# A change to a kernel

A Trainium2 kernel in raw Bass. Each change is traced through the code before it is run; then its result is given, and at the end why.

## The inputs

From the reference program:

~~~python
D_MODEL = 1024
BATCH = 1
SEQ = 256
DEPTH = 2
D_FF = 3 * D_MODEL
FFN_CONV = 3
N_BRANCH = 3
LRU_WIDTH = D_MODEL // 2
LRU_BLOCKS = 8
LRU_BLOCK_DIM = LRU_WIDTH // LRU_BLOCKS
LRU_CONV = 4
LRU_C = 8.0
DIFF_HEADS = 4
DIFF_HEAD_DIM = D_MODEL // 16
DIFF_WIDTH = DIFF_HEADS * 2 * DIFF_HEAD_DIM
ROT_DIM = DIFF_HEAD_DIM // 4
ROPE_THETA = 500000.0
Q_BLOCK = 128
RWKV_HEAD_DIM = 64
RWKV_WIDTH = D_MODEL // 2
RWKV_HEADS = RWKV_WIDTH // RWKV_HEAD_DIM
DECAY_LORA = 64
AAA_LORA = 64
GATE_LORA = 128
MV_LORA = 32
RWKV_COLS = 3 * RWKV_WIDTH + DECAY_LORA + AAA_LORA + GATE_LORA
NORM_EPS = 1e-6
SUBLN_EPS = 1e-5
GN_EPS = 64e-5
O_LX = N_BRANCH * D_MODEL
O_LY = O_LX + LRU_WIDTH
O_Q = O_LY + LRU_WIDTH
O_K = O_Q + DIFF_WIDTH
O_V = O_K + DIFF_WIDTH
O_RW = O_V + DIFF_WIDTH
IN_COLS = O_RW + RWKV_COLS
kernel_name = "hybrid_rglru_diffattn_rwkv7_adaln_block"
~~~

The reference program's inputs, by name, type and shape:

~~~text
x: float32 [1, 256, 1024]
c: float32 [1, 1024]
positions: int32 [1, 256]
w_mod: float32 [2, 1024, 6144]
b_mod: float32 [2, 6144]
norm1_g: float32 [2, 1024]
norm2_g: float32 [2, 1024]
final_g: float32 [1024]
w_in: float32 [2, 1024, 7424]
w_merge_a: float32 [2, 512, 1024]
w_merge_b: float32 [2, 512, 1024]
w_merge_c: float32 [2, 512, 1024]
w_out: float32 [2, 1024, 1024]
lru_conv_w: float32 [2, 4, 512]
lru_conv_b: float32 [2, 512]
lru_wa: float32 [2, 8, 64, 64]
lru_ba: float32 [2, 8, 64]
lru_wx: float32 [2, 8, 64, 64]
lru_bx: float32 [2, 8, 64]
lru_lambda: float32 [2, 512]
diff_lq1: float32 [2, 64]
diff_lk1: float32 [2, 64]
diff_lq2: float32 [2, 64]
diff_lk2: float32 [2, 64]
diff_subln_g: float32 [2, 128]
rwkv_mu: float32 [2, 1792]
rwkv_w0: float32 [2, 512]
rwkv_w2: float32 [2, 64, 512]
rwkv_a0: float32 [2, 512]
rwkv_a2: float32 [2, 64, 512]
rwkv_g2: float32 [2, 128, 512]
rwkv_kk: float32 [2, 512]
rwkv_ka: float32 [2, 512]
rwkv_rk: float32 [2, 8, 64]
rwkv_lnx_g: float32 [2, 512]
rwkv_lnx_b: float32 [2, 512]
rwkv_v0: float32 [1, 512]
rwkv_v1: float32 [1, 1024, 32]
rwkv_v2: float32 [1, 32, 512]
rwkv_vmu: float32 [1, 32]
ffn_up: float32 [2, 1024, 6144]
ffn_conv_w: float32 [2, 3, 6144]
ffn_conv_b: float32 [2, 6144]
ffn_down: float32 [2, 3072, 1024]
~~~

## The kernel

This version passes the check below. Parts that the changes do not touch are left out, as marked.

~~~python
import math
from contextlib import ExitStack
import numpy as np
import concourse.bass as bass
from concourse import mybir
ALU = mybir.AluOpType
ACT = mybir.ActivationFunctionType
F32 = mybir.dt.float32
F32R = mybir.dt.float32r
I32 = mybir.dt.int32
AX_X = mybir.AxisListType.X
P = 128
D = 1024
S = 256
L = 2
KT = D // P
W = 512
WT = W // P
FT = 3 * D // P
CH = 64
NCH = S // CH
RW, LR, AT, GA, OU, UP, DN, PAIRS = 0, 7, 11, 17, 35, 39, 63, 75
EARLY = 10
MLP = PAIRS - UP
FIRST = 16
SLOTS = 4
PAIR = 2048
_NAMES = [("n1g", 8), ("n2g", 8), ("bmod", 48), ("mu", 14), ("w0", 4), ("a0", 4), ("v0", 4), ("ba", 4), ("bx", 4),
          ("kk", 4), ("ka", 4), ("rk", 4), ("lng", 4), ("lnb", 4), ("vmu", 1), ("sub", 1), ("cw", 16), ("cb", 4),
          ("lam", 4), ("fw", 144), ("fb", 48), ("fg", 8), ("cc", 8)]
COL, NP = {}, 0
# ... lines 32 to 34 left out
(IDENT, BLOCKS, M_LOW, M_UP, M_UPI, M_L1, M_U1, M_U2, M_U4, M_U8, M_U16, M_U32, ROT) = range(13)
NMAT = 13
NEG0 = NMAT * P
RESET = NEG0 + 256
FREQ = RESET + 256
NC_ = FREQ + 1
WL, WG, WA, WX = 0, 512, 1024, 1536
SQ2PI = 2.0 * math.pi
MAGIC = 1.5 * 2.0 ** 23
# ... lines 44 to 46 left out
PI_IN = 3.1415925
EM05 = math.exp(-0.5)
def lambda_init(l):
    return 0.8 - 0.6 * math.exp(-0.3 * l)
def gate_at(k):
    return GA + k if k < EARLY else GA + k + 4
def merge_at(p):
    return GA + EARLY + p if p < 4 else GA + 12 + p
MERGES = {merge_at(p): p for p in range(6)}
def banks_of(g):
    l, k = divmod(g, PAIRS)
    if k in MERGES:
        return [(2 * MERGES[k]) % 4, (2 * MERGES[k] + 1) % 4]
    return [g % 4]
def _emptied():
    count, out = [0] * 4, []
    for g in range(L * PAIRS):
        out.append(list(count))
        if not DN <= g % PAIRS < PAIRS - 4:
            for b in banks_of(g):
                count[b] += 1
    return out
EMPTIED = _emptied()
FILL = [16, 16, 16, 8, 8, 8, 8, 8, 8, 8, 7, 7, 7, 7, 7, 7, 7, 7]
FILLED = np.cumsum(FILL) // 16
SCORES = [(0, 0, 0, 4), (0, 1, 0, 4), (1, 0, 0, 2), (1, 1, 0, 2), (1, 0, 2, 2), (1, 1, 2, 2)]
SCORE_BANK = [6, 7, 4, 5, 6, 7]
LEVELS = [M_U2, M_U4, M_U8, M_U16, M_U32]
def solve_steps():
    steps = [("ak", 0, 0, 4), ("ak", 1, 0, 5), ("n", 0, 0, 6), ("n", 1, 0, 7), ("nt", 0, 0, 4), ("nt", 1, 0, 5)]
    other = 6
    for v in range(len(LEVELS)):
        for kind in ("m", "x", "xt"):
            if kind == "xt" and v == len(LEVELS) - 1:
                continue
            for par in (0, 1):
                steps.append((kind, par, v, other + par))
            other = 10 - other
    return steps
STEPS = solve_steps()
NSTEP = len(STEPS)
def step_no(kind, par, v):
    return next(i for i, s in enumerate(STEPS) if s[:3] == (kind, par, v))
def trunk_kernel(nc, wmain, wmod, small, v1v2, params, consts, lqk, x_t, positions, y_t):
    ctx = ExitStack()
    with ctx:
        def sb(name, shape, dt=F32):
            return ctx.enter_context(nc.sbuf_tensor(name, shape, dt))
        def sem(name):
            return ctx.enter_context(nc.semaphore(name))
        X = sb("X", [P, KT, S])
        H = sb("H", [P, KT, S])
# ... lines 99 to 101 left out
        C = sb("C", [P, NC_])
        PR = sb("PR", [P, L, NP])
        PH = sb("PH", [P, L, 20])
        SW = sb("SW", [P, 2048])
        COS = sb("COS", [P, S])
        SIN = sb("SIN", [P, S])
        at_g = nc.sbuf_base
        G = sb("G", [P, FT, S])
        at_r = nc.sbuf_base
        R = sb("R", [P, 24, S])
        at_k = nc.sbuf_base + WT * S * 4
        ZS = sb("ZS", [P, 12, S])
        AB = sb("AB", [P, WT, S])
        KK = sb("KK", [P, WT, S])
        GG = sb("GG", [P, WT, S])
        BON = sb("BON", [P, WT, S])
        E = sb("E", [P, WT, S])
        WY = sb("WY", [P, 2, W])
        at_y = nc.sbuf_base
        YA = sb("YA", [P, WT, S])
        YB = sb("YB", [P, WT, S])
        at_tk = nc.sbuf_base
        TK = sb("TK", [P, 16, S])
        WH = nc.alloc_sbuf_tensor_at("WH", [P, 2, PAIR], F32R, offset=at_k)
        WLO = nc.alloc_sbuf_tensor_at("WLO", [P, 2, PAIR], F32R, offset=at_k + 16 * S * 4)
        HH = nc.alloc_sbuf_tensor_at("HH", [P, KT, S], F32R, offset=at_y)
        HL = nc.alloc_sbuf_tensor_at("HL", [P, KT, S], F32R, offset=at_tk + 8 * S * 4)
        GH = nc.alloc_sbuf_tensor_at("GH", [P, FT, S], F32R, offset=at_g)
        GL = nc.alloc_sbuf_tensor_at("GL", [P, FT, S], F32R, offset=at_r)
        RT = sb("RT", [P, S])
# ... lines 132 to 137 left out
        MIDS, GF, MX, LSUM = 24, 40, 52, 60
        FH = 68
        ps = ctx.enter_context(nc.psum_tensor("ps", [P, 8, 512], F32))
        V_, K_, R_ = ZS[:, 0:4, :], ZS[:, 4:8, :], ZS[:, 8:12, :]
        LD, CUM = G[:, 14:18, :], G[:, 18:22, :]
        V1 = G[:, 22, :].rearrange("p (k m) -> p k m", k=KT)
        V2 = YB[:, 0:2, :].rearrange("p a b -> p (a b)")
        ZX, XC, LRA, LRI = TK[:, 0:4, :], TK[:, 4:8, :], TK[:, 8:12, :], TK[:, 12:16, :]
        QK, VR = R[:, 0:8, :], R[:, 8:12, :]
        VF = R[:, 0:4, :]
        AVT = R[:, 12:16, :].rearrange("p a b -> p (a b)").rearrange("p (t w) -> p t w", t=2)
        S0 = R[:, 16:20, :].rearrange("p a b -> p (a b)").rearrange("p (c h k) -> p c h k", c=2, h=4)
        S1 = TK[:, 8:16, :].rearrange("p (c h) k -> p c h k", c=2)
        PT = R[:, 0:8, :].rearrange("p (t h) q -> p t h q", t=2)
        def tok(i):
            return TK[:, 4 * i:4 * i + 4, :].rearrange("p a b -> p (a b)").rearrange("p (t w) -> p t w", t=2)
        AT_, BT_, KT_, VT_ = tok(0), tok(1), tok(2), tok(3)
        def mats(a, b):
            return R[:, a:b, :].rearrange("p a b -> p (a b)").rearrange("p (g j s) -> p g j s", j=4, s=P)
        TTm, Nm, Tm, Mm = mats(0, 8), mats(8, 12), mats(12, 16), mats(16, 20)
# ... lines 158 to 160 left out
        GM = [ge[:, 0], ge[:, 1], ga[:, 0]]
        ST = ga[:, 1]
        UB = TK[:, 0:4, :].rearrange("p (u t) s -> p u t s", u=2)
        TP = TK[:, 4:6, :]
        def first_blocks(g):
            buf, i = ((G, g), (R, g - 3), (TK, g - 6))[(g >= 3) + (g >= 6)]
            return buf[:, 8 * i:8 * i + 8, :].rearrange("p (n a) b -> p n (a b)", n=2)
        def mat(i):
            return C[:, i * P:(i + 1) * P]
        def col(l, name, i=0, n=1):
            return PR[:, l, COL[name] + i:COL[name] + i + n]
        def flat(ap):
            return ap.rearrange("p a b -> p (a b)")
        def over(ap, n):
            return ap.unsqueeze(1).broadcast_to([ap.shape[0], n, ap.shape[1]])
        def along(ap, n):
            return ap.unsqueeze(2).broadcast_to([ap.shape[0], ap.shape[1], n])
        def quad(b):
            return ps[:, b, :].rearrange("p (j s) -> p j s", j=4)
        def duo(b):
            return ps[:, b, :].rearrange("p (t s) -> p t s", t=2)
        s_w = [sem(f"pair_landed{i}") for i in range(SLOTS)]
        s_m = [sem(f"mod_block_landed{i}") for i in range(2)]
# ... lines 184 to 188 left out
        bank_free = [sem(f"bank_free{i}") for i in range(4)]
# ... lines 190 to 194 left out
        step = sem("dve_step")
# ... lines 196 to 206 left out
        ya_ready = sem("ya_ready")
# ... lines 208 to 215 left out
        t_mm, t_ev, t_init, w1_mm, w1_ev = (sem("solve_products"), sem("solve_read"), sem("solve_begun"),
                                            sem("akv_summed"), sem("akv_ready"))
# ... lines 218 to 220 left out
                                                     sem("state_ready"), sem("out_summed"), sem("out_ready"))
        gn_mm, gn_c, gn_sq, gn_rt, yc_ready = (sem("norm_summed"), sem("centred"), sem("centred_squared"),
                                               sem("norm_rooted"), sem("yc_ready"))
        gn_inv = sem("norm_inverse_root")
        mg_ready = sem("merged_ready")
        cv_step = sem("first_taps_done")
        u_begun, cv_done, gl_done, g_ready = sem("conv_begun"), sem("conv_done"), sem("gelu_done"), sem("hidden_split")
        hi_ready, lo_ready, half_done = sem("weights_high_ready"), sem("weights_low_ready"), sem("half_pair_done")
        hh_ready, hl_ready, g_prod, gh_ready = (sem("input_high_ready"), sem("input_low_ready"), sem("hidden_multiplied"),
                                                sem("hidden_high_ready"))
        n_step, n_astep = [0], [0]
        def tick(n):
            n[0] += 1
            return 1
        block = ctx.enter_context(nc.Block())
        @block.sync
        def _(sp):
# ... lines 238 to 243 left out
            sp.dma_start(E[:, 0:2, :].rearrange("p a b -> p (a b)"), lqk.partition_broadcast(P)).then_inc(s_par, 16)
            sp.dma_start(YA[:, 0, :].bitcast(I32), positions.partition_broadcast(P)).then_inc(s_par, 16)
            def pair(g):
                if g >= PAIRS and g < PAIRS + SLOTS:
                    sp.wait_ge(lo_ready, 2 * (g - UP - SLOTS + 1))
                elif g >= SLOTS:
                    sp.wait_ge(pair_done, g - SLOTS + 1)
                sp.dma_start(ring[:, g % SLOTS, :], wmain[g]).then_inc(s_w[g % SLOTS], 16)
# ... lines 252 to 281 left out
        def _(pool):
            pool.memset(SW[:, WA:WA + 2 * W], 0.0).then_inc(bd_zero, 1)
            pool.memset(sm[:, ONE1:ONE1 + 1], 1.0).then_inc(bd_zero, 1)
            pool.memset(sm[:, EPS6:EPS6 + 1], 1e-6).then_inc(bd_zero, 1)
            pool.memset(sm[:, EPS5:EPS5 + 1], 1e-5).then_inc(bd_zero, 1)
            pool.memset(sm[:, EPSG:EPSG + 1], 64e-5).then_inc(bd_zero, 1)
            pool.memset(ones[:, :], 1.0).then_inc(bd_zero, 1)
            def mod_blocks(a, b):
                for n in range(a, b):
                    if n >= FIRST + 2:
                        pool.wait_ge(mod_used, n - 1)
                    pool.dma_start(mring[:, n % 2, :], wmod[n]).then_inc(s_m[n % 2], 16)
            for l in range(L):
                m0 = FIRST + 48 * l
                mod_blocks(m0 + 2 * l, m0 + 18)
                for tt in range(2):
                    if tt:
                        mod_blocks(m0 + 18, m0 + 26)
                    base = NSTEP * (2 * l + tt)
                    for par in range(2):
                        pool.wait_ge(t_ev, base + step_no("n", par, 0) + 1)
                        if tt:
                            pool.wait_ge(t_mm, base + step_no("n", par, 0) + 1)
                        pool.tensor_tensor(Tm[:, par], Nm[:, par], over(mat(M_L1), 4), ALU.mult).then_inc(t_init, 1)
                        pool.wait_ge(t_init, 6 * (2 * l + tt) + 3 * par + 1)
                        pool.tensor_tensor(Tm[:, par], Tm[:, par], over(mat(IDENT), 4), ALU.add).then_inc(t_init, 1)
                        pool.wait_ge(t_ev, base + step_no("nt", par, 0) + 1)
                        pool.tensor_tensor(TTm[:, 2 * tt + par], TTm[:, 2 * tt + par], over(mat(IDENT), 4),
                                           ALU.add).then_inc(t_init, 1)
                mod_blocks(m0 + 26, m0 + 32)
                pool.wait_ge(zy_ev, 4 * (l + 1))
                pool.wait_ge(yb_ready, 2 * (l + 1))
                for c in range(3):
                    gf = sm[:, GF:GF + 12].rearrange("p (j c) -> p j c", c=3)[:, :, c]
                    pool.tensor_tensor(GM[c], along(gf, P), over(mat(BLOCKS), 4), ALU.mult).then_inc(gm_ready, 1)
                for n in range(8):
                    m = 2 * (n % 4)
                    br = 1 + n // 4
                    g = PAIRS * l + merge_at(2 + n // 2)
                    b = banks_of(g)[n % 2]
                    pool.wait_ge(bank_free[b], EMPTIED[g][b] + 1)
                    if n >= 4:
                        pool.wait_ge(mg_ready, 8 * l + n - 3)
                    pool.tensor_tensor(G[:, m:m + 2, :], G[:, m:m + 2, :], G[:, 8 * br + m:8 * br + m + 2, :],
                                       ALU.add).then_inc(mg_ready, 1)
                if l == 0:
                    mod_blocks(48, 66)
        @block.scalar
        def _(act):
            A = nc.scalar.activation
# ... lines 332 to 334 left out
            def squares(n):
                for m in range(KT):
                    if n:
                        g = PAIRS * ((n - 1) // 2) + (OU if n % 2 else PAIRS - 4) + m // 2
                        act.wait_ge(bank_free[g % 4], EMPTIED[g][g % 4] + 1)
                    if m == 0 and n:
                        act.wait_ge(pair_done, PAIRS * ((n - 1) // 2) + (OU + 4 if n % 2 else PAIRS))
# ... lines 342 to 348 left out
            def shifts(n, u):
                for m in range(KT):
                    act.wait_ge(h_pre, 8 * n + m + 1)
                    if m == 0:
                        act.wait_ge(mod_ready, u + 1)
                    if n % 2:
                        if m == 0:
                            act.wait_ge(pair_done, PAIRS * (n // 2) + OU)
                        A(HH[:, m, :], H[:, m, :], ACT.Identity, bias=mod[:, u, m:m + 1]).then_inc(hh_ready, 1)
                    A(H[:, m, :], H[:, m, :], ACT.Identity, bias=mod[:, u, m:m + 1]).then_inc(h_ready, 1)
            def evac(l, k, out, func=ACT.Identity, scale=1.0):
                g = PAIRS * l + k
                act.wait_ge(pair_done, g + 1)
                return A(out, duo(g % 4), func, scale=scale).then_inc(bank_free[g % 4], 1)
            for l in range(L):
# ... lines 364 to 436 left out
                gates_out = [0]
                def gates(point):
                    done = int(FILLED[point]) if point < len(FILL) else (EARLY if point == 99 else 12)
                    while gates_out[0] < done:
                        k = gates_out[0]
                        g = PAIRS * l + gate_at(k)
                        act.wait_ge(pair_done, g + 1)
                        if k == 0:
                            act.wait_ge(feat, 4 * (l + 1))
                        A(G[:, 2 * k:2 * k + 2, :], duo(g % 4), ACT.Tanh, scale=0.5).then_inc(bank_free[g % 4], 1)
                        gates_out[0] += 1
                gates(0)
# ... lines 449 to 452 left out
                act.wait_ge(lq_ready, l + 1)
                A(LRA, LRA, ACT.Sqrt, scale=-1.0).then_inc(lq_rt, 1)
                for tt in range(2):
                    gates(2 + tt)
                    act.wait_ge(mx_ready, 2 * l + tt + 1)
                    sc = S0 if tt == 0 else S1
                    for c in range(2):
                        for h in range(4):
                            A(sc[:, c, h, :], sc[:, c, h, :], ACT.Exp, scale=0.125, bias=sm[:, MX + 4 * c + h:MX + 4 * c + h + 1],
                              accum_out=sm[:, LSUM + 4 * c + h:LSUM + 4 * c + h + 1]).then_inc(p_exp, 1)
                gates(4)
                for n, (kt, qt) in enumerate(((0, 0), (0, 1), (1, 1))):
                    act.wait_ge(pt_mm, 3 * l + n + 1)
                    A(PT[:, kt, :, qt * P:(qt + 1) * P], quad(4 + n), ACT.Copy).then_inc(pt_ev, 1)
                gates(5)
                for n, b in enumerate((7, 4)):
# ... lines 469 to 473 left out
                for n in range(2):
                    act.wait_ge(astep, n_astep[0] - 1 + n)
                    A(E[:, 2 * n:2 * n + 2, :], E[:, 2 * n:2 * n + 2, :], ACT.Exp, scale=-0.5).then_inc(as_rt, 1)
                gates(6)
                for n in range(8):
                    act.wait_ge(tk_mm, 8 * l + n + 1)
                    if n == 0:
                        act.wait_ge(ya_ready, 4 * (l + 1))
                        act.wait_ge(pt_mm, 3 * (l + 1))
                    A(tok(n // 2)[:, n % 2, :], ps[:, 4 + n % 4, :], ACT.Copy).then_inc(tk_ev, 1)
                gates(7)
                for tt in range(2):
                    act.wait_ge(w1_mm, 2 * l + tt + 1)
                    A(WY[:, tt, :], ps[:, 6, :], ACT.Copy).then_inc(w1_ev, 1)
                    for v in range(5):
                        gates(8 + 5 * tt + v)
                for n in range(4):
                    act.wait_ge(zy_mm, 4 * l + n + 1)
                    if n < 2:
                        A(KK[:, :, n * P:(n + 1) * P], quad(4 + n), ACT.Copy).then_inc(zy_ev, 1)
                    else:
                        A(WY[:, n - 2, :], ps[:, 4 + n, :], ACT.Copy).then_inc(zy_ev, 1)
                gates(99)
                for tt in range(2):
                    act.wait_ge(o_mm, 2 * l + tt + 1)
                    A(AB[:, :, tt * P:(tt + 1) * P], quad(6 + tt), ACT.Copy).then_inc(o_ev, 1)
                act.wait_ge(gn_c, 2 * l + 2)
                A(E[:, :, :], AB[:, :, :], ACT.Square).then_inc(gn_sq, 1)
                for b in range(2):
                    act.wait_ge(gn_mm, 4 * l + 3 + b)
                    A(E[:, 2 * b:2 * b + 2, :], duo(6 + b), ACT.Ln, scale=1.0 / 64, bias=sm[:, EPSG:EPSG + 1]).then_inc(gn_rt, 1)
                for b in range(2):
                    act.wait_ge(gn_rt, 2 * l + 1 + b)
# ... lines 507 to 509 left out
                def high(i, n, early=False):
                    b = (g0 + n) % 4
                    act.wait_ge(s_w[b], i * 16 + 16 * ((g0 + n) // 4 + 1))
                    for h in range(2):
                        part = slice(h * D, h * D + D)
                        if early:
                            act.wait_ge(pair_done, PAIRS * l + OU)
                        elif h == 0:
                            act.wait_ge(half_done, i * 4 + (MLP * l + n - 1))
                        else:
                            act.wait_ge(pair_done, i * 4 + (g0 + n - 1))
                        A(WH[:, n % 2, part], ring[:, b, part], ACT.Copy).then_inc(hi_ready, 1)
# ... lines 522 to 525 left out
                def begin(i, q, first=False):
                    b = (g0 + q) % 4
                    act.wait_ge(pair_done, i * 4 + (g0 + q + 1))
                    if not (first and q < 2):
                        act.wait_ge(g_prod, i * 4 + (FT * l + q - 1))
                    for t in range(2):
                        j = i * 4 + (q + FT * t)
                        A(UB[:, q % 2, t, :], duo(b)[:, t, :], ACT.Identity, scale=PR[:, l, bass.ds(j + (COL["fw"] + 96), 1)],
                          bias=PR[:, l, bass.ds(j + COL["fb"], 1)]).then_inc(u_begun, 1)
                def gelu(i, q):
                    act.wait_ge(cv_done, i * 4 + (FT * l + q + 1))
                    A(UB[:, q % 2, 0, :], UB[:, q % 2, 0, :], ACT.Gelu_apprx_tanh).then_inc(gl_done, 1)
                def hidden_high(i, q):
                    act.wait_ge(g_prod, i * 4 + (FT * l + q + 1))
                    A(GH[:, bass.ds(i * 4 + q, 1), :], TP[:, q % 2:q % 2 + 1, :], ACT.Copy).then_inc(gh_ready, 1)
                def act_tile(i, q, first=False):
                    high(i, q + 2)
                    begin(i, q, first)
                    if not (first and q < 1):
                        gelu(i, q - 1)
                    if not (first and q < 2):
                        hidden_high(i, q - 2)
# ... lines 548 to 562 left out
        def _(dve):
            V = nc.vector
            def after():
                dve.wait_ge(step, n_step[0])
# ... lines 567 to 640 left out
            def mod_vector(u):
                dve.wait_ge(mod_mm, u + 1)
                lay = 0 if u < 6 else 1
                V.tensor_tensor(mod[:, u, :], ps[:, 7, 0:8], col(lay, "bmod", 8 * (u % 6), 8), ALU.add).then_inc(mod_ready, 1)
            def mod_unit(u):
                for kt in range(8):
                    mod_block(8 * u + kt)
                mod_vector(u)
# ... lines 649 to 651 left out
            def mod_beside(n):
                for _ in range(n):
                    mod_block(beside[0])
                    beside[0] += 1
            def norm(n, gain, u):
                if u is None:
                    A_ = gain
                else:
                    dve.wait_ge(mod_ready, u + 1)
                    V.scalar_tensor_tensor(Acol[:, :], mod[:, u, :], 1.0, gain, ALU.add, ALU.mult).then_inc(step, tick(n_step))
                    A_ = Acol
                    after()
                dve.wait_ge(x_rt, n + 1)
                for m in range(KT):
                    V.scalar_tensor_tensor(H[:, m, :], X[:, m, :], A_[:, m:m + 1], RT[:, :], ALU.mult, ALU.mult).then_inc(h_pre, 1)
            def shift(src, dst, n, l, mu, out=None):
                V.tensor_tensor(dst[:, :, 1:S], src[:, :, 0:S - 1], src[:, :, 1:S], ALU.subtract).then_inc(step, tick(n_step))
                V.tensor_scalar(dst[:, :, 0:1], src[:, :, 0:1], -1.0, None, ALU.mult).then_inc(step, tick(n_step))
                after()
                for j in range(n):
                    i = V.scalar_tensor_tensor(dst[:, j, :], dst[:, j, :], col(l, "mu", mu + j), src[:, j, :], ALU.mult, ALU.add)
                    if out is None:
                        i.then_inc(step, tick(n_step))
                    else:
                        i.then_inc(out, 1)
            for l in range(L):
# ... lines 678 to 843 left out
                for k in (LR + 2, LR + 3):
                    g = PAIRS * l + k
                    dve.wait_ge(bank_free[g % 4], EMPTIED[g][g % 4] + 1)
                for j in range(4):
                    V.tensor_tensor(YA[:, j, :], YA[:, j, :], ZX[:, j, :], ALU.mult).then_inc(ya_ready, 1)
                read_scores(1)
                mod_beside(2)
# ... lines 851 to 854 left out
                    V.scalar_tensor_tensor(YB[:, 2 * n:2 * n + 2, :], duo(b), sm[:, SUBG + l:SUBG + l + 1], e,
                                           ALU.mult, ALU.mult).then_inc(yb_ready, 1)
                mod_vector(6 * l + 3)
                for tt in range(2):
                    base = NSTEP * (2 * l + tt)
                    if tt:
                        mod_vector(6 * l + 4)
                    for n, (kind, par, v, b) in enumerate(STEPS):
                        dve.wait_ge(t_mm, base + n + 1)
                        if kind == "ak":
                            V.tensor_tensor(Mm[:, par], quad(b), over(mat(M_UP), 4), ALU.mult).then_inc(t_ev, 1)
                        elif kind == "n":
                            V.tensor_tensor(Nm[:, par], quad(b), over(mat(M_LOW), 4), ALU.mult).then_inc(t_ev, 1)
                        elif kind == "nt":
                            V.tensor_tensor(TTm[:, 2 * tt + par], quad(b), over(mat(M_U1), 4), ALU.mult).then_inc(t_ev, 1)
                        elif kind == "m":
                            V.tensor_tensor(Mm[:, par], quad(b), over(mat(LEVELS[v]), 4), ALU.mult).then_inc(t_ev, 1)
                        elif kind == "x":
                            T_ = TTm[:, 2 * tt + par]
                            V.tensor_tensor(T_, T_, quad(b), ALU.add).then_inc(t_ev, 1)
                            if par == 1 and v:
                                mod_beside(2)
                        else:
                            T_ = Tm[:, par]
                            V.tensor_tensor(T_, T_, quad(b), ALU.add).then_inc(t_ev, 1)
                for n in range(8):
                    dst = (RKm if n % 2 == 0 else RBm)[:, n // 2]
                    dve.wait_ge(rb_mm, 8 * l + n + 1)
                    V.tensor_tensor(dst, quad(4 + n % 4), over(mat(M_UPI), 4), ALU.mult).then_inc(rb_ev, 1)
                for c in range(NCH):
                    tt, rows = c // 2, slice(64 * (c % 2), 64 * (c % 2) + 64)
# ... lines 886 to 888 left out
                    if c < NCH - 1:
                        dve.wait_ge(s_mm, 3 * l + c + 1)
                        dve.wait_ge(gm_ready, 3 * l + c + 1)
                        if c == 0:
                            V.tensor_tensor(ST, quad(5), GM[c], ALU.mult).then_inc(st_ready, 1)
                        else:
                            dve.wait_ge(st_ready, 3 * l + c)
                            V.tensor_tensor(ST, ST, quad(5), ALU.add).then_inc(step, tick(n_step))
                            after()
                            V.tensor_tensor(ST, ST, GM[c], ALU.mult).then_inc(st_ready, 1)
                def gated(p):
                    br, half = p // 2, p % 2
                    g = PAIRS * l + merge_at(p)
                    dve.wait_ge(pair_done, g + 1)
                    for i, b in enumerate(banks_of(g)):
                        m = 4 * half + 2 * i
                        gate = G[:, 8 * br + m:8 * br + m + 2, :]
                        V.scalar_tensor_tensor(gate, gate, 1.0, duo(b), ALU.add, ALU.mult).then_inc(bank_free[b], 1)
                def gates_in(a, b):
                    for k in range(a, b):
                        g = PAIRS * l + gate_at(k)
                        dve.wait_ge(bank_free[g % 4], EMPTIED[g][g % 4] + 1)
                gates_in(4, 8)
                for p in range(4):
                    gated(p)
                for b in range(2):
                    dve.wait_ge(gn_mm, 4 * l + 1 + b)
                    o = AB[:, 2 * b:2 * b + 2, :]
                    V.scalar_tensor_tensor(o, duo(4 + b), -1.0 / 64, o, ALU.mult, ALU.add).then_inc(gn_c, 1)
                dve.wait_ge(gn_inv, 2 * (l + 1))
                V.tensor_tensor(AB[:, :, :], AB[:, :, :], E[:, :, :], ALU.mult).then_inc(step, tick(n_step))
                after()
                for j in range(4):
                    V.tensor_scalar(AB[:, j, :], AB[:, j, :], col(l, "lng", j), col(l, "lnb", j), ALU.mult, ALU.add).then_inc(step, tick(n_step))
                after()
                V.tensor_tensor(AB[:, :, :], AB[:, :, :], BON[:, :, :], ALU.add).then_inc(step, tick(n_step))
                after()
                V.tensor_tensor(AB[:, :, :], AB[:, :, :], GG[:, :, :], ALU.mult).then_inc(yc_ready, 1)
                mod_vector(6 * l + 5)
                gates_in(8, 12)
                for p in (4, 5):
                    gated(p)
# ... lines 931 to 934 left out
                def residuals(g0, scale):
                    for g in range(g0, g0 + 4):
                        dve.wait_ge(pair_done, g + 1)
                        for i in range(2):
                            m = 2 * (g - g0) + i
                            ins = V.scalar_tensor_tensor(X[:, m, :], duo(g % 4)[:, i, :], scale[:, m:m + 1], X[:, m, :],
                                                         ALU.mult, ALU.add)
                        ins.then_inc(bank_free[g % 4], 1)
                g0 = PAIRS * l + UP
                def low(i, n):
                    b = (g0 + n) % 4
                    for h in range(2):
                        part = slice(h * D, h * D + D)
                        dve.wait_ge(hi_ready, i * 8 + (2 * (MLP * l + n) + h + 1))
                        V.tensor_tensor(WLO[:, n % 2, part], ring[:, b, part], WH[:, n % 2, part].bitcast(F32),
                                        ALU.subtract).then_inc(lo_ready, 1)
# ... lines 951 to 958 left out
                def conv_read(i, q):
                    if q < 0:
                        return i + EMPTIED[g0 + q + 4][(g0 + q) % 4]
                    return i + (EMPTIED[g0 + q][(g0 + q) % 4] + 1)
                def taps(i, q):
                    b = (g0 + q) % 4
                    for d in (1, 2):
                        for t in range(2):
                            j = i * 4 + (q + FT * t)
                            dve.wait_ge(u_begun if d == 1 else cv_step, i * 8 + (2 * (FT * l + q) + (2 if d == 1 else 1 + t)))
                            ins = V.scalar_tensor_tensor(UB[:, q % 2, t, d:S], duo(b)[:, t, 0:S - d],
                                                         PR[:, l, bass.ds(j + (COL["fw"] + 48 * (2 - d)), 1)], UB[:, q % 2, t, d:S],
                                                         ALU.mult, ALU.add)
                            ins.then_inc(cv_step if d == 1 else (cv_done, bank_free[b])[t], 1)
                def product(i, q):
                    dve.wait_ge(gl_done, i * 4 + (FT * l + q + 1))
                    dve.wait_ge(bank_free[(g0 + q) % 4], conv_read(i, q))
                    V.tensor_tensor(TP[:, q % 2, :], UB[:, q % 2, 0, :], UB[:, q % 2, 1, :], ALU.mult).then_inc(g_prod, 1)
                def hidden_low(i, q):
                    dve.wait_ge(gh_ready, i * 4 + (FT * l + q + 1))
                    V.tensor_tensor(GL[:, bass.ds(i * 4 + q, 1), :], TP[:, q % 2:q % 2 + 1, :],
                                    GH[:, bass.ds(i * 4 + q, 1), :].bitcast(F32), ALU.subtract).then_inc(g_ready, 1)
                def up_tile(i, q, first=False):
                    low(i, q + 2)
                    taps(i, q)
                    if not (first and q < 2):
                        hidden_low(i, q - 2)
                    if not (first and q < 1):
                        product(i, q - 1)
# ... lines 988 to 1013 left out
        def _(pe):
            MM = nc.tensor.matmul
            def mod_sum(u):
                pe.wait_ge(mod_used, 8 * (u + 1))
                if u:
                    pe.wait_ge(mod_ready, u)
                for j in range(KT):
                    i = MM(ps[:, 7, j:j + 1], macc[:, j * P:(j + 1) * P], sm[:, ONE1:ONE1 + 1], start=True, stop=True)
                i.then_inc(mod_mm, 1)
            def ones_sum(n):
                for m in range(KT):
                    pe.wait_ge(x_sq, 8 * n + m + 1)
                    i = MM(ps[:, 4, 0:S], ones[:, :], H[:, m, :], start=(m == 0), stop=(m == KT - 1))
                i.then_inc(x_ss, 1)
            def landed(g):
                pe.wait_ge(s_w[g % 4], 16 * (g // 4 + 1))
            def emptied(g, b):
                if EMPTIED[g][b]:
                    pe.wait_ge(bank_free[b], EMPTIED[g][b])
            def w_of(g, m, k, n=KT):
                return ring[:, g % 4, (m * n + k) * P:(m * n + k + 1) * P]
            def product(l, k, rhs, wait_h=None):
                g = PAIRS * l + k
                landed(g)
                emptied(g, g % 4)
                for m in range(2):
                    for i in range(KT):
                        if wait_h is not None and m == 0:
                            pe.wait_ge(h_ready, wait_h + i + 1)
                        last = MM(ps[:, g % 4, m * S:(m + 1) * S], w_of(g, m, i), rhs[:, i, :], start=(i == 0), stop=(i == KT - 1))
                last.then_inc(pair_done, 1)
            pe.wait_ge(bd_zero, 6)
            for l in range(L):
# ... lines 1047 to 1145 left out
                def scores(n):
                    t, c, h0, nh = SCORES[n]
                    rows = slice(64 * c, 64 * c + 64)
                    nk = P * (t + 1)
                    for i in range(nh):
                        h = h0 + i
                        last = MM(ps[:, SCORE_BANK[n], i * nk:(i + 1) * nk], QK[rows, h, t * P:(t + 1) * P], QK[rows, 4 + h, 0:nk],
                                  start=True, stop=True)
                    last.then_inc(sc_mm, 1)
# ... lines 1155 to 1204 left out
                for tt in range(2):
# ... lines 1206 to 1210 left out
                    for n, (kind, par, v, b) in enumerate(STEPS):
                        rows = slice(64 * par, 64 * par + 64)
                        t_ = 2 * tt + par
                        if kind in ("ak", "n", "nt"):
                            if kind != "nt":
                                if tt == 0:
                                    pe.wait_ge(tk_ev, 8 * l + 8)
                                else:
                                    pe.wait_ge(t_ev, base)
                            else:
                                pe.wait_ge(t_ev, base + par + 1)
                            if tt and (kind, par) == ("n", 1):
                                pe.wait_ge(mod_ready, 6 * l + 5)
                            a, bb = {"ak": (K_, KK), "n": (KK, AB), "nt": (AB, KK)}[kind]
                            for j in range(4):
                                last = MM(quad(b)[:, j, :], a[rows, j, cols], bb[rows, j, cols], start=True, stop=True)
                        elif kind == "m":
                            if v == 0:
                                pe.wait_ge(t_init, 6 * (2 * l + tt) + 3 * par + 3)
                                pe.wait_ge(w1_ev, 2 * l + tt + 1)
                            else:
                                pe.wait_ge(t_ev, base + step_no("x", par, v - 1) + 1)
                            for j in range(4):
                                last = MM(quad(b)[:, j, :], Nm[:, par, j, :], TTm[:, t_, j, :], start=True, stop=True)
                        elif kind == "x":
                            pe.wait_ge(t_ev, base + step_no("m", par, v) + 1)
                            if v:
                                pe.wait_ge(t_ev, base + step_no("xt", par, v - 1) + 1)
                            for j in range(4):
                                last = MM(quad(b)[:, j, :], Tm[:, par, j, :], Mm[:, par, j, :], start=True, stop=True)
                        else:
                            for j in range(4):
                                last = MM(quad(b)[:, j, :], Mm[:, par, j, :], Tm[:, par, j, :], start=True, stop=True)
                        last.then_inc(t_mm, 1)
                        if n == 5:
                            pe.wait_ge(t_ev, base + 4)
                            for j in range(4):
                                for p2 in range(2):
# ... lines 1249 to 1281 left out
                def read_part(tt, m, tokm, first):
                    for j in range(4):
                        for p2 in range(2):
                            h = 2 * j + p2
                            last = MM(quad(6 + tt)[64 * p2:64 * p2 + 64, j, :], tokm[:, tt, h * 64:(h + 1) * 64], m[:, 2 * tt + p2, j, :],
                                      start=(first and j == 0), stop=False, skip_group_check=True)
                    return last
# ... lines 1289 to 1292 left out
                for c in range(NCH):
# ... lines 1294 to 1315 left out
                    if hf == 1:
                        read_part(tt, RBm, WY, False).then_inc(o_mm, 1)
                def merge(p, y):
                    g = PAIRS * l + merge_at(p)
                    landed(g)
                    for i, b in enumerate(banks_of(g)):
                        emptied(g, b)
                        for m in (2 * i, 2 * i + 1):
                            for k in range(4):
                                last = MM(ps[:, b, (m % 2) * S:(m % 2 + 1) * S], w_of(g, m, k, 4), y[:, k, :], start=(k == 0), stop=(k == 3))
                    last.then_inc(pair_done, 1)
                pe.wait_ge(ya_ready, 4 * (l + 1))
                merge(0, YA)
                for b in range(2):
                    pe.wait_ge(o_ev, 2 * (l + 1))
                    MM(ps[:, 4 + b, :], mat(BLOCKS), AB[:, 2 * b:2 * b + 2, :], start=True, stop=True).then_inc(gn_mm, 1)
                merge(1, YA)
                pe.wait_ge(yb_ready, 2 * (l + 1))
                merge(2, YB)
                merge(3, YB)
                pe.wait_ge(gn_sq, l + 1)
                for b in range(2):
                    MM(ps[:, 6 + b, :], mat(BLOCKS), E[:, 2 * b:2 * b + 2, :], start=True, stop=True).then_inc(gn_mm, 1)
                pe.wait_ge(gn_rt, 2 * (l + 1))
                mod_sum(6 * l + 5)
                for k in range(EARLY, 12):
                    product(l, gate_at(k), H)
                pe.wait_ge(yc_ready, l + 1)
                merge(4, AB)
                merge(5, AB)
                pe.wait_ge(mg_ready, 8 * (l + 1))
                for j in range(4):
                    product(l, OU + j, G)
                ones_sum(2 * l + 1)
                g0 = PAIRS * l + UP
                def passes(out, n, m, k, high, low, start, stop):
                    at = slice((m * KT + k) * P, (m * KT + k + 1) * P)
                    MM(out, WH[:, n % 2, at], high, start=start, stop=False, skip_group_check=True)
                    MM(out, WH[:, n % 2, at], low, start=False, stop=False, skip_group_check=True)
                    return MM(out, WLO[:, n % 2, at], high, start=False, stop=stop, skip_group_check=True)
                def up(i, q, first=False):
                    g = g0 + q
                    b = g % 4
                    pe.wait_ge(bank_free[b], i + EMPTIED[g][b])
                    for m in range(2):
                        pe.wait_ge(lo_ready, i * 8 + (2 * (MLP * l + q) + m + 1))
                        for k in range(KT):
                            if first and q == 0 and m == 0:
                                pe.wait_ge(hl_ready, KT * l + k + 1)
                            last = passes(ps[:, b, m * S:(m + 1) * S], q, m, k, HH[:, k, :], HL[:, k, :], k == 0, k == KT - 1)
                        last.then_inc((half_done, pair_done)[m], 1)
# ... lines 1367 to 1396 left out
def kernel(x, c, positions, w_mod, b_mod, norm1_g, norm2_g, final_g, w_in, w_merge_a, w_merge_b, w_merge_c, w_out,
# ... lines 1398 to 1403 left out
    def blocks(w):
        return w.reshape(w.shape[0] // P, P, w.shape[1] // P, P).transpose(2, 0, 1, 3)
    def pairs(b):
        return b.reshape(-1, 16, P, P).transpose(0, 2, 1, 3).reshape(-1, P, PAIR)
    def tiles(v):
        return v.reshape(-1, P).T
# ... lines 1410 to 1427 left out
        def bd(w):
            return w.reshape(4, 2, 64, 64).transpose(1, 2, 0, 3).reshape(P, 256)
# ... lines 1430 to 1445 left out
    def level(s):
        return (i // (2 * s) == j // (2 * s)) & (i // s % 2 == 0) & (j // s % 2 == 1)
# ... lines 1448 to 1466 left out
    args = [nc.dram_tensor(f"{n}_dram", a.shape, mybir.dt.from_np(a.dtype), kind="ExternalInput").ap() for n, a in arrays.items()]
    args.append(nc.dram_tensor("y_dram", (P, KT, S), F32, kind="ExternalOutput").ap())
# ... lines 1469 to 1473 left out
~~~

## The check

Each version is built for the chip and then run in the instruction-level simulator with its race detector on. The run must end, and the outputs must be finite and agree with the reference within bounds. A version can fail by a data race, a semaphore race, a deadlock, NaN or inf, wrong values, a read of memory that it has not written, or a refusal by the build. The simulator fills memory that was never written with NaN and refuses most reads of bytes that still belong to an earlier tile.

## Change 1, to the kernel above

~~~diff
--- before.py
+++ after.py
@@ -20,7 +20,7 @@
 CH = 64
 NCH = S // CH
 RW, LR, AT, GA, OU, UP, DN, PAIRS = 0, 7, 11, 17, 35, 39, 63, 75
-EARLY = 10
+EARLY = 12
 MLP = PAIRS - UP
 FIRST = 16
 SLOTS = 4
@@ -67,7 +67,7 @@
                 count[b] += 1
     return out
 EMPTIED = _emptied()
-FILL = [16, 16, 16, 8, 8, 8, 8, 8, 8, 8, 7, 7, 7, 7, 7, 7, 7, 7]
+FILL = [16, 16, 24, 16, 16, 4, 8, 12] + [8] * 10
 FILLED = np.cumsum(FILL) // 16
 SCORES = [(0, 0, 0, 4), (0, 1, 0, 4), (1, 0, 0, 2), (1, 1, 0, 2), (1, 0, 2, 2), (1, 1, 2, 2)]
 SCORE_BANK = [6, 7, 4, 5, 6, 7]
@@ -177,6 +177,10 @@
             return ap.unsqueeze(2).broadcast_to([ap.shape[0], ap.shape[1], n])
         def quad(b):
             return ps[:, b, :].rearrange("p (j s) -> p j s", j=4)
+        def every_other(ap, odd):
+            if len(ap.shape) == 2:
+                return ap.rearrange("p (n two) -> p n two", two=2)[:, :, odd]
+            return ap.rearrange("p j (n two) -> p j n two", two=2)[:, :, :, odd]
         def duo(b):
             return ps[:, b, :].rearrange("p (t s) -> p t s", t=2)
         s_w = [sem(f"pair_landed{i}") for i in range(SLOTS)]
@@ -221,8 +225,9 @@
                                                      sem("state_ready"), sem("out_summed"), sem("out_ready"))
         gn_mm, gn_c, gn_sq, gn_rt, yc_ready = (sem("norm_summed"), sem("centred"), sem("centred_squared"),
                                                sem("norm_rooted"), sem("yc_ready"))
+        i_ready = sem("identities_ready")
         gn_inv = sem("norm_inverse_root")
-        mg_ready = sem("merged_ready")
+        mg_ready, merged = sem("two_branches_merged"), sem("merged_ready")
         cv_step = sem("first_taps_done")
         u_begun, cv_done, gl_done, g_ready = sem("conv_begun"), sem("conv_done"), sem("gelu_done"), sem("hidden_split")
         hi_ready, lo_ready, half_done = sem("weights_high_ready"), sem("weights_low_ready"), sem("half_pair_done")
@@ -294,34 +299,18 @@
             for l in range(L):
                 m0 = FIRST + 48 * l
                 mod_blocks(m0 + 2 * l, m0 + 18)
-                for tt in range(2):
-                    if tt:
-                        mod_blocks(m0 + 18, m0 + 26)
-                    base = NSTEP * (2 * l + tt)
-                    for par in range(2):
-                        pool.wait_ge(t_ev, base + step_no("n", par, 0) + 1)
-                        if tt:
-                            pool.wait_ge(t_mm, base + step_no("n", par, 0) + 1)
-                        pool.tensor_tensor(Tm[:, par], Nm[:, par], over(mat(M_L1), 4), ALU.mult).then_inc(t_init, 1)
-                        pool.wait_ge(t_init, 6 * (2 * l + tt) + 3 * par + 1)
-                        pool.tensor_tensor(Tm[:, par], Tm[:, par], over(mat(IDENT), 4), ALU.add).then_inc(t_init, 1)
-                        pool.wait_ge(t_ev, base + step_no("nt", par, 0) + 1)
-                        pool.tensor_tensor(TTm[:, 2 * tt + par], TTm[:, 2 * tt + par], over(mat(IDENT), 4),
-                                           ALU.add).then_inc(t_init, 1)
-                mod_blocks(m0 + 26, m0 + 32)
+                mod_blocks(m0 + 18, m0 + 32)
                 pool.wait_ge(zy_ev, 4 * (l + 1))
                 pool.wait_ge(yb_ready, 2 * (l + 1))
                 for c in range(3):
                     gf = sm[:, GF:GF + 12].rearrange("p (j c) -> p j c", c=3)[:, :, c]
                     pool.tensor_tensor(GM[c], along(gf, P), over(mat(BLOCKS), 4), ALU.mult).then_inc(gm_ready, 1)
-                for n in range(8):
+                for n in range(4):
                     m = 2 * (n % 4)
                     br = 1 + n // 4
                     g = PAIRS * l + merge_at(2 + n // 2)
                     b = banks_of(g)[n % 2]
                     pool.wait_ge(bank_free[b], EMPTIED[g][b] + 1)
-                    if n >= 4:
-                        pool.wait_ge(mg_ready, 8 * l + n - 3)
                     pool.tensor_tensor(G[:, m:m + 2, :], G[:, m:m + 2, :], G[:, 8 * br + m:8 * br + m + 2, :],
                                        ALU.add).then_inc(mg_ready, 1)
                 if l == 0:
@@ -453,13 +442,13 @@
                 act.wait_ge(lq_ready, l + 1)
                 A(LRA, LRA, ACT.Sqrt, scale=-1.0).then_inc(lq_rt, 1)
                 for tt in range(2):
-                    gates(2 + tt)
                     act.wait_ge(mx_ready, 2 * l + tt + 1)
                     sc = S0 if tt == 0 else S1
                     for c in range(2):
                         for h in range(4):
                             A(sc[:, c, h, :], sc[:, c, h, :], ACT.Exp, scale=0.125, bias=sm[:, MX + 4 * c + h:MX + 4 * c + h + 1],
                               accum_out=sm[:, LSUM + 4 * c + h:LSUM + 4 * c + h + 1]).then_inc(p_exp, 1)
+                    gates(2 + tt)
                 gates(4)
                 for n, (kt, qt) in enumerate(((0, 0), (0, 1), (1, 1))):
                     act.wait_ge(pt_mm, 3 * l + n + 1)
@@ -474,6 +463,8 @@
                 for n in range(2):
                     act.wait_ge(astep, n_astep[0] - 1 + n)
                     A(E[:, 2 * n:2 * n + 2, :], E[:, 2 * n:2 * n + 2, :], ACT.Exp, scale=-0.5).then_inc(as_rt, 1)
+                A(TTm.rearrange("p g j s -> p (g j) s"), over(mat(IDENT), 16), ACT.Copy).then_inc(i_ready, 1)
+                A(Tm.rearrange("p g j s -> p (g j) s"), over(mat(IDENT), 8), ACT.Copy).then_inc(i_ready, 1)
                 gates(6)
                 for n in range(8):
                     act.wait_ge(tk_mm, 8 * l + n + 1)
@@ -483,6 +474,9 @@
                     A(tok(n // 2)[:, n % 2, :], ps[:, 4 + n % 4, :], ACT.Copy).then_inc(tk_ev, 1)
                 gates(7)
                 for tt in range(2):
+                    if tt:
+                        act.wait_ge(t_mm, NSTEP * (2 * l + 1))
+                        A(Tm.rearrange("p g j s -> p (g j) s"), over(mat(IDENT), 8), ACT.Copy).then_inc(i_ready, 1)
                     act.wait_ge(w1_mm, 2 * l + tt + 1)
                     A(WY[:, tt, :], ps[:, 6, :], ACT.Copy).then_inc(w1_ev, 1)
                     for v in range(5):
@@ -855,6 +849,9 @@
                     V.scalar_tensor_tensor(YB[:, 2 * n:2 * n + 2, :], duo(b), sm[:, SUBG + l:SUBG + l + 1], e,
                                            ALU.mult, ALU.mult).then_inc(yb_ready, 1)
                 mod_vector(6 * l + 3)
+                def blocks_of_two(at, src, mask, odd):
+                    m = every_other(mat(mask), odd).unsqueeze(1).broadcast_to([P, 4, 64])
+                    return V.tensor_tensor(E[:, at, :].rearrange("p (j n) -> p j n", j=4), every_other(src, odd), m, ALU.mult)
                 for tt in range(2):
                     base = NSTEP * (2 * l + tt)
                     if tt:
@@ -866,7 +863,19 @@
                         elif kind == "n":
                             V.tensor_tensor(Nm[:, par], quad(b), over(mat(M_LOW), 4), ALU.mult).then_inc(t_ev, 1)
                         elif kind == "nt":
-                            V.tensor_tensor(TTm[:, 2 * tt + par], quad(b), over(mat(M_U1), 4), ALU.mult).then_inc(t_ev, 1)
+                            blocks_of_two(par, quad(b), M_U1, 1).then_inc(t_ev, 1)
+                            if par:
+                                for p2 in range(2):
+                                    dve.wait_ge(t_ev, base + step_no("n", p2, 0) + 1)
+                                    blocks_of_two(2 + p2, Nm[:, p2], M_L1, 0).then_inc(step, tick(n_step))
+                                dve.wait_ge(i_ready, 3 * l + 2 + tt)
+                                dve.wait_ge(t_ev, base + n + 1)
+                                for p2 in range(2):
+                                    for at, T_, odd in ((p2, TTm[:, 2 * tt + p2], 1), (2 + p2, Tm[:, p2], 0)):
+                                        if at >= 2:
+                                            dve.wait_ge(step, n_step[0] - 1 + p2)
+                                        V.tensor_tensor(every_other(T_, odd), every_other(T_, odd),
+                                                        E[:, at, :].rearrange("p (j n) -> p j n", j=4), ALU.add).then_inc(t_init, 1)
                         elif kind == "m":
                             V.tensor_tensor(Mm[:, par], quad(b), over(mat(LEVELS[v]), 4), ALU.mult).then_inc(t_ev, 1)
                         elif kind == "x":
@@ -904,17 +913,22 @@
                         m = 4 * half + 2 * i
                         gate = G[:, 8 * br + m:8 * br + m + 2, :]
                         V.scalar_tensor_tensor(gate, gate, 1.0, duo(b), ALU.add, ALU.mult).then_inc(bank_free[b], 1)
+                    if br == 2:
+                        for i, b in enumerate(banks_of(g)):
+                            m = 4 * half + 2 * i
+                            dve.wait_ge(mg_ready, 4 * l + m // 2 + 1)
+                            dve.wait_ge(bank_free[b], EMPTIED[g][b] + 1)
+                            V.tensor_tensor(G[:, m:m + 2, :], G[:, m:m + 2, :], G[:, 16 + m:18 + m, :], ALU.add).then_inc(merged, 1)
                 def gates_in(a, b):
                     for k in range(a, b):
                         g = PAIRS * l + gate_at(k)
                         dve.wait_ge(bank_free[g % 4], EMPTIED[g][g % 4] + 1)
-                gates_in(4, 8)
-                for p in range(4):
-                    gated(p)
                 for b in range(2):
                     dve.wait_ge(gn_mm, 4 * l + 1 + b)
                     o = AB[:, 2 * b:2 * b + 2, :]
                     V.scalar_tensor_tensor(o, duo(4 + b), -1.0 / 64, o, ALU.mult, ALU.add).then_inc(gn_c, 1)
+                gates_in(4, 8)
+                gated(0)
                 dve.wait_ge(gn_inv, 2 * (l + 1))
                 V.tensor_tensor(AB[:, :, :], AB[:, :, :], E[:, :, :], ALU.mult).then_inc(step, tick(n_step))
                 after()
@@ -924,6 +938,8 @@
                 V.tensor_tensor(AB[:, :, :], AB[:, :, :], BON[:, :, :], ALU.add).then_inc(step, tick(n_step))
                 after()
                 V.tensor_tensor(AB[:, :, :], AB[:, :, :], GG[:, :, :], ALU.mult).then_inc(yc_ready, 1)
+                for p in (1, 2, 3):
+                    gated(p)
                 mod_vector(6 * l + 5)
                 gates_in(8, 12)
                 for p in (4, 5):
@@ -1226,7 +1242,7 @@
                                 last = MM(quad(b)[:, j, :], a[rows, j, cols], bb[rows, j, cols], start=True, stop=True)
                         elif kind == "m":
                             if v == 0:
-                                pe.wait_ge(t_init, 6 * (2 * l + tt) + 3 * par + 3)
+                                pe.wait_ge(t_init, 4 * (2 * l + tt) + 2 * par + 2)
                                 pe.wait_ge(w1_ev, 2 * l + tt + 1)
                             else:
                                 pe.wait_ge(t_ev, base + step_no("x", par, v - 1) + 1)
@@ -1324,26 +1340,26 @@
                             for k in range(4):
                                 last = MM(ps[:, b, (m % 2) * S:(m % 2 + 1) * S], w_of(g, m, k, 4), y[:, k, :], start=(k == 0), stop=(k == 3))
                     last.then_inc(pair_done, 1)
-                pe.wait_ge(ya_ready, 4 * (l + 1))
-                merge(0, YA)
                 for b in range(2):
                     pe.wait_ge(o_ev, 2 * (l + 1))
                     MM(ps[:, 4 + b, :], mat(BLOCKS), AB[:, 2 * b:2 * b + 2, :], start=True, stop=True).then_inc(gn_mm, 1)
+                pe.wait_ge(ya_ready, 4 * (l + 1))
+                merge(0, YA)
+                pe.wait_ge(gn_sq, l + 1)
+                for b in range(2):
+                    MM(ps[:, 6 + b, :], mat(BLOCKS), E[:, 2 * b:2 * b + 2, :], start=True, stop=True).then_inc(gn_mm, 1)
                 merge(1, YA)
+                pe.wait_ge(gn_rt, 2 * (l + 1))
+                mod_sum(6 * l + 5)
                 pe.wait_ge(yb_ready, 2 * (l + 1))
                 merge(2, YB)
                 merge(3, YB)
-                pe.wait_ge(gn_sq, l + 1)
-                for b in range(2):
-                    MM(ps[:, 6 + b, :], mat(BLOCKS), E[:, 2 * b:2 * b + 2, :], start=True, stop=True).then_inc(gn_mm, 1)
-                pe.wait_ge(gn_rt, 2 * (l + 1))
-                mod_sum(6 * l + 5)
                 for k in range(EARLY, 12):
                     product(l, gate_at(k), H)
                 pe.wait_ge(yc_ready, l + 1)
                 merge(4, AB)
                 merge(5, AB)
-                pe.wait_ge(mg_ready, 8 * (l + 1))
+                pe.wait_ge(merged, 4 * (l + 1))
                 for j in range(4):
                     product(l, OU + j, G)
                 ones_sum(2 * l + 1)
~~~

### Trace

1. Hunks in order.
- `EARLY` goes 10 → 12, which moves `gate_at`, `merge_at`, `MERGES`, `EMPTIED`.
- `FILL` gets new counts.
- `every_other` is a new view helper.
- New semaphores: `i_ready`, `merged`.
- Pool: the `Tm`/`TTm` set-up is removed, mod blocks are joined, and the merge loop goes 8 → 4.
- ACT: `gates(2 + tt)` moves after the exps, and identity copies go into `TTm` (R 0:8) and `Tm` (R 12:16), the latter again at tt=1.
- DVE: `blocks_of_two` goes into E rows 0:4, with adds into `TTm`/`Tm`; branch 2 is added in `gated`; gn centring moves ahead of the gates and `gated(1..3)` after `yc_ready`.
- PE: new `t_init` target; gn sums, merges and `mod_sum` reordered; final wait on `merged`.

2. Indices. `gate_at(k)` = 17..28. `merge_at(p)` = 29, 30, 31, 32 for p<4, then `GA + 12 + p` = 33, 34. `OU` = 35. Every slot is used once and PE order follows g: gates, merges 0-3, merges 4-5, out. `range(EARLY, 12)` is empty.

3. Does the filler still cover all gates? 16+16+24+16+16+4+8+12 = 112, plus 80 = 192 = 12·16. `FILLED` is 1,2,3,4,5,5,6,7,7,8,8,9,9,10,10,11,11,12. `gates(99)` gives `EARLY` = 12, all completed by point 17. The body of fill is left out and is not guessed at; neither is the host packing in weights.

4. Can PE starve on a bank because `gates(2 + tt)` is later? Gate 4 (bank of gate 0) starts at MM 64, in point 3, and needs gate 0, which `gates(0)` emptied. Gate 5 starts at 80, in point 4, and needs gate 1. Gate 6 starts at 96, in point 6, and needs gate 2, emptied after the tt=0 exps. Gate 7 starts at 112, in point 8, and needs gate 3, emptied at `gates(3)`. In solve tt=1, gate 11 starts at 176 (point 16) and needs gate 7, read at point 9. Each need is met by an earlier ACT point.

5. Do earlier gates overwrite live G rows? Gate 10 writes G 20:22 and gate 11 writes G 22:24, over `CUM` and `V1`; gate 7 writes `LD`. Gate 0 already waits `feat` at 4(l+1), and the token products follow the decayed features. The left-out derived lines hold the last reads. `ge` and `ga` are left out too; Pool writes GM after `zy_ev` and `yb_ready`, which fits a buffer freed by the zy products and E freed by the yb reads. This stays the least visible point.

6. Identity copies. `over(mat(IDENT), 16)` is [128,16,128], against `TTm` (g=4, j=4) → 16; `Tm` has g=2 → 8. Shapes agree. Is R 0:8 (`PT`) or R 12:16 (`AVT`) still read? ACT has just run the -0.5 exps on E, which scale the attention output held in the AV banks; those statistics need both AV products complete, so `PT` and `AVT` are finished. `S0` is R 16:20, untouched.

7. tt=1 copy of `Tm`: `act.wait_ge(t_mm, NSTEP * (2 * l + 1))` is reached when the last tt=0 product ends. The last reader of `Tm` is x at v=4, and it waited for `xt` v=3, so DVE writes are behind it as well. Cycle check: ACT needs only tt=0 products; DVE at tt=1 needs `i_ready` 3l+3; PE needs `t_init` for m v=0. ACT's `w1_mm` wait stands after the copy. Nothing circular.

8. `i_ready` counts: layer 0 gives 1, 2, then 3; the waits `3 * l + 2 + tt` are 2 and 3. Layer 1 gives 4, 5, 6; the waits are 5 and 6. Each covers the copies it needs.

9. Values. `level(s)` puts nonzeros at even-block i and odd-block j, so `M_U1` has odd columns only and its mirror `M_L1` even columns only. `every_other(..., 1)` and `(..., 0)` match. E row [256] splits as 4×64; source [128,4,64], mask [128,4,64]. Identity plus those columns equals the old sum, on the diagonal too.

10. DVE waits. At n=5, `t_ev` ≥ base+6 covers both E 0:2 writes. For at=2, `n_step[0] - 1` covers the first L1 product; for at=3, `n_step[0]` covers the second. The `Nm` reads wait at base+3 and base+4. A DVE read straight after a DVE write is unsafe without a semaphore (the Trainium skill, VectorE page, on DRAIN), and each such pair here has one.

11. `t_init`: four per tt, in order TTm0, Tm0, TTm1, Tm1. PE waits 4(2l+tt)+2par+2: par 0 at 2 covers both of par 0, par 1 at 4. For l=1, tt=1 it is 14 and 16, matching the total. The later DVE `x` adds follow PE products that waited for it.

12. E lifetime. The yb reads of E are issued first; the first E write waits for nt's `t_mm`, whose PE wait `t_ev` base+1 follows a later DVE completion. Pool overwrites E with GM after `zy_ev`, which follows m v=0 and hence the `t_init` increments of the adds. ACT squares into E only after `gn_c`, later on DVE than the last GM read.

13. Pool. `mod_blocks(m0 + 18, m0 + 32)` keeps the `mod_used` wait per block. DVE consumes m0+16..24 beside tt=0 and to m0+32 beside tt=1, with no dependence on Pool beyond these blocks. The dropped `Tm` work has no remaining waiter but `t_init`, retargeted.

14. Tail cycle check. PE: gn sums in banks 4,5 after `o_ev`, merge 0, wait `gn_sq`, gn sums in 6,7, merge 1, `gn_rt`, `mod_sum`, merge 2. DVE: `gn_c`, `gates_in(4, 8)`, `gated(0)`, `gn_inv`, yc, `gated(1..3)`. `gn_sq` needs only `gn_c`. Merge 2 (banks 0,1) needs `gated(0)`; merge 3 needs `gated(1)`, which needs merge 1 and, ahead of it on DVE, `gn_inv` and yc. Merge 4 needs `gated(2)` and yc. Progress exists everywhere.

15. Does gated(0) see gates 0-3? `gates_in(4, 8)` waits for the later count on all four banks, so the earlier ones are covered. `mod_sum` writes bank 7 after `gn_rt` 2(l+1), so the Ln reads are complete; `mod_ready` 6l+5 came at solve tt=1, and `mod_used` 48(l+1) by its end.

16. Merging. Pool n=0..3 waits for `gated(2)`/`gated(3)` per bank, with br=1, m=0,2,4,6, giving `mg_ready` 4l+1..4l+4. DVE p=4: m=0,2 waits 4l+1, 4l+2; p=5: 4l+3, 4l+4. The own product is fenced by `EMPTIED[g][b] + 1`. `16 + m:18 + m` is two rows. PE waits `merged` 4(l+1), all four sums in each layer.

17. Weighing. No printed line fails. The riskiest access is the early ACT write of identities over `PT` and `AVT`; it is closed because the statistics behind the -0.5 exps need both AV products complete. The weaker spot is gates 10 and 11 landing in G 20:24 during the solve, closed in print only by `feat` and partly out of sight. The forecast is a pass.

Verdict before the run: it passes the check (chance of passing: 77 in 100).

### Result

The version passed the check.

## Why change 1 passed

A near version failed with a semaphore race:

~~~text
SemaphoreRace: DVE (I-2530) waits for semaphore $210 merged_ready >= 2, which can be met by Pool (I-461) (incremented it to 2) and also by DVE (I-2528) (incremented it to 5): on hardware the wait may pass after either.
~~~

From that version to this one (the hunks that bear on the fault; 11 others are left out):

~~~diff
--- before.py
+++ after.py
@@ -222,6 +226,7 @@
         gn_mm, gn_c, gn_sq, gn_rt, yc_ready = (sem("norm_summed"), sem("centred"), sem("centred_squared"),
                                                sem("norm_rooted"), sem("yc_ready"))
+        i_ready = sem("identities_ready")
         gn_inv = sem("norm_inverse_root")
-        mg_ready = sem("merged_ready")
+        mg_ready, merged = sem("two_branches_merged"), sem("merged_ready")
         cv_step = sem("first_taps_done")
         u_begun, cv_done, gl_done, g_ready = sem("conv_begun"), sem("conv_done"), sem("gelu_done"), sem("hidden_split")
@@ -906,7 +917,7 @@
                         for i, b in enumerate(banks_of(g)):
                             m = 4 * half + 2 * i
-                            dve.wait_ge(mg_ready, 8 * l + m // 2 + 1)
+                            dve.wait_ge(mg_ready, 4 * l + m // 2 + 1)
                             dve.wait_ge(bank_free[b], EMPTIED[g][b] + 1)
-                            V.tensor_tensor(G[:, m:m + 2, :], G[:, m:m + 2, :], G[:, 16 + m:18 + m, :], ALU.add).then_inc(mg_ready, 1)
+                            V.tensor_tensor(G[:, m:m + 2, :], G[:, m:m + 2, :], G[:, 16 + m:18 + m, :], ALU.add).then_inc(merged, 1)
                 def gates_in(a, b):
                     for k in range(a, b):
@@ -1349,5 +1360,5 @@
                 merge(4, AB)
                 merge(5, AB)
-                pe.wait_ge(mg_ready, 8 * (l + 1))
+                pe.wait_ge(merged, 4 * (l + 1))
                 for j in range(4):
                     product(l, OU + j, G)
~~~

The change splits the final merge over two engines. Pool adds branch 1 into `G[:, m:m + 2, :]`, then DVE adds branch 2 into the same rows.

In the near version both engines incremented `mg_ready`. DVE's first add (`m` = 0) waits only for 1, so its own increment could lift the semaphore to 2 before Pool's second add had ended. The message names this for layer 0: the wait `>= 2` can be met by Pool I-461, or by DVE I-2528, which on the simulated schedule came as the fifth. DVE would then add into rows 2:4 that Pool may still be updating. `bank_free` does not help, because it tracks the gated products and not Pool's sum.

In the passing version `merged` is separate. Pool alone increments `mg_ready`, four per layer, so `dve.wait_ge(mg_ready, 4 * l + m // 2 + 1)` counts 1 to 4 and then 5 to 8, and Pool's (n+1)th increment is what each value means. DVE alone increments `merged`, and PE waits for `4 * (l + 1)` before the output products. The deciding rule comes from the message: a wait must not be reachable by an increment that it did not count, unless that increment is ordered after the wait or after the increments that the wait counted. The old kernel also had one incrementer, Pool, for all eight adds. A chip run is not run.

The trace in hindsight. The forecast was right. Step 16 decided it: it recounts `mg_ready` at 4l+1 to 4l+4 from Pool, the matching DVE waits, and `merged` at 4(l+1). It checks the numbers but never asks why two semaphores are needed, which is the fault of the near version. Steps 5, 6, 12 and 17 rest partly on left-out lines: the last reads of `CUM` and `V1`, the ends of `PT` and `AVT`, and the places of `ge` and `ga`. The pass settles those doubts for the simulator only.

To carry over. When part of a chain of adds moves to a second engine, list every instruction that increments the semaphore between them, and check that the waiting engine's own increments cannot stand in for the other engine's.
